# A change to a kernel

A Trainium2 kernel in raw Bass. Each change is traced through the code before it is run; then its result is given, and at the end why.

## The inputs

From the reference program:

~~~python
D_MODEL = 1024
BATCH = 1
SEQ = 256
DEPTH = 2
GRID_W = 64
CTX_LEN = 256
EPS = 1e-6
ROPE_BASE = 10000.0
QBLOCK = 128
N_MOD = 6
MLA_HEADS = 4
MLA_Q_RANK = 256
MLA_KV_RANK = 128
MLA_NOPE = 64
MLA_ROPE = 32
MLA_V = 64
MLA_SCALE = (MLA_NOPE + MLA_ROPE) ** -0.5
SWA_HEADS = 4
SWA_KV_HEADS = 2
SWA_HEAD_DIM = 64
SWA_WINDOW = 128
SWA_SCALE = SWA_HEAD_DIM ** -0.5
DIFF_HEADS = 4
DIFF_QK = 32
DIFF_V = 64
DIFF_SCALE = DIFF_QK ** -0.5
POOL_WINDOWS = (2, 4, 8, 16)
POOL_GROUP = 64
MIX_A = MLA_HEADS * MLA_V
MIX_B = SWA_HEADS * SWA_HEAD_DIM
MIX_C = DIFF_HEADS * DIFF_V
MIX_D = len(POOL_WINDOWS) * POOL_GROUP
D_MIX = MIX_A + MIX_B + MIX_C + MIX_D
IN_SIZES = (MLA_Q_RANK, MLA_KV_RANK, MLA_ROPE,
            SWA_HEADS * SWA_HEAD_DIM, SWA_KV_HEADS * SWA_HEAD_DIM, SWA_KV_HEADS * SWA_HEAD_DIM,
            2 * DIFF_HEADS * DIFF_QK, 2 * DIFF_HEADS * DIFF_QK, DIFF_HEADS * DIFF_V,
            MIX_D)
D_IN = sum(IN_SIZES)
N_EXPERT_GROUPS = 4
D_EXPERT = 512
def setup_inputs(seed: int = 0) -> dict:
    key = jax.random.key(seed)
    ks = jax.random.split(key, 24)
    f32 = jnp.float32
    def nrm(k, shape, scale):
        return jax.random.normal(k, shape, f32) * scale
    return {
        "x": nrm(ks[0], (BATCH, SEQ, D_MODEL), 1.0),
        "c": nrm(ks[1], (BATCH, D_MODEL), 1.0),
        "ctx": nrm(ks[2], (BATCH, CTX_LEN, D_MODEL), 1.0),
        "c_ctx": nrm(ks[3], (D_MODEL,), 1.0),
        "ada_w": nrm(ks[4], (DEPTH, D_MODEL, N_MOD * D_MODEL), 0.5 * D_MODEL ** -0.5),
        "ada_b": nrm(ks[5], (DEPTH, N_MOD * D_MODEL), 0.02),
        "norm_g": 1.0 + nrm(ks[6], (DEPTH, 4, D_MODEL), 0.05),
        "w_in": nrm(ks[7], (DEPTH, D_MODEL, D_IN), D_MODEL ** -0.5),
        "mla_q_gain": 1.0 + nrm(ks[8], (DEPTH, MLA_Q_RANK), 0.05),
        "mla_kv_gain": 1.0 + nrm(ks[9], (DEPTH, MLA_KV_RANK), 0.05),
        "mla_w_uq": nrm(ks[10], (DEPTH, MLA_Q_RANK, MLA_HEADS * (MLA_NOPE + MLA_ROPE)), MLA_Q_RANK ** -0.5),
        "mla_w_ukv": nrm(ks[11], (DEPTH, MLA_KV_RANK, MLA_HEADS * (MLA_NOPE + MLA_V)), MLA_KV_RANK ** -0.5),
        "swa_sink": nrm(ks[12], (DEPTH, SWA_HEADS), 0.5),
        "diff_lambda": nrm(ks[13], (DEPTH, 4, DIFF_QK), 0.1),
        "diff_subln": 1.0 + nrm(ks[14], (DEPTH, DIFF_V), 0.05),
        "pool_w": nrm(ks[15], (DEPTH, len(POOL_WINDOWS), POOL_GROUP, POOL_GROUP), POOL_GROUP ** -0.5),
        "pool_scale": 1.0 + nrm(ks[16], (DEPTH, MIX_D), 0.1),
        "w_out": nrm(ks[17], (DEPTH, D_MIX, D_MODEL), D_MIX ** -0.5),
        "router_gw": nrm(ks[18], (DEPTH, D_MODEL, N_EXPERT_GROUPS), D_MODEL ** -0.5),
        "router_gb": nrm(ks[19], (DEPTH, N_EXPERT_GROUPS), 0.01),
        "router_ew": nrm(ks[20], (DEPTH, D_MODEL, N_EXPERTS), D_MODEL ** -0.5),
        "router_eb": nrm(ks[21], (DEPTH, N_EXPERTS), 0.01),
        "exp_w_gu": nrm(ks[22], (DEPTH, N_EXPERTS, D_MODEL, 2 * D_EXPERT), D_MODEL ** -0.5),
        "exp_w_down": nrm(ks[23], (DEPTH, N_EXPERTS, D_EXPERT, D_MODEL), D_EXPERT ** -0.5),
    }
def setup_inputs(seed=0):
    import zlib
    import numpy as np
    out = dict(_drawn_inputs(seed))
    spreads = {}
    factors = {'mla_kv_gain': 8.0,
     'swa_sink': 64.0,
     'router_gb': 3.499,
     'diff_subln': 5.161,
     'router_eb': 5.585}
    for name, (base, spread) in spreads.items():
        noise = np.random.default_rng([zlib.crc32(name.encode()), seed]).standard_normal(out[name].shape)
        drawn = base * np.exp(spread * noise) if base else spread * noise
        out[name] = jnp.asarray(drawn.astype(out[name].dtype))
    for name, factor in factors.items():
        out[name] = (out[name] * factor).astype(out[name].dtype)
    return out
~~~

## The kernel

This version passes the check below. Parts that the changes do not touch are left out, as marked.

~~~python
import concourse.bass as bass
from concourse import mybir
from contextlib import ExitStack
import numpy as np
F32 = mybir.dt.float32
BF16 = mybir.dt.bfloat16
I32 = mybir.dt.int32
ALU = mybir.AluOpType
ACT = mybir.ActivationFunctionType
AX = mybir.AxisListType
ds = bass.ds
P = 128
D = 1024
KD = D // P
SEQ = 256
NTOK = 512
DEPTH = 2
# ... lines 18 to 25 left out
DIFF_QK = 32
DIFF_SCALE = DIFF_QK ** -0.5
N_EXP, N_GRP, PER_GRP, F_EXP = 16, 4, 4, 512
BLK = 32
MORE = NTOK // BLK - 1
QUADS = P // BLK
MAXBLK = (2 * NTOK + N_EXP * (BLK - 1)) // BLK
COLS = MAXBLK + 3
# ... lines 34 to 39 left out
CST = {}
def constants():
    cols, parts = 0, []
    def put(name, a):
        nonlocal cols
        full = np.zeros((P, a.shape[1]), np.float32)
        full[:a.shape[0]] = a
        CST[name] = (cols, cols + a.shape[1])
        cols += a.shape[1]
        parts.append(full)
# ... lines 50 to 58 left out
        row = np.repeat(np.arange(rows), GRID_W).astype(np.float32)
# ... lines 60 to 86 left out
    put("earlier", np.tile((np.arange(4)[None, :] < np.arange(4)[:, None]).reshape(1, 16), (P, 1)))
    for layer, tiles in ((0, 4), (1, 2)):
        put(f"within{layer}", np.tile(np.arange(16 * tiles) % tiles > 0, (P, 1)))
    put("count", np.tile(np.arange(64), (P, 1)))
    put("quad", np.arange(P)[:, None] // BLK)
    for layer, tiles in ((0, 4), (1, 2)):
        put(f"token{layer}", QUADS * np.tile(np.arange(P)[:, None] + P * np.arange(tiles)[None], (1, 2)))
    half = (np.arange(P) // DIFF_QK) % 2
# ... lines 95 to 100 stand in the diff
    def __init__(self, nc, ctx, known):
        self.nc, self.ctx, self.known = nc, ctx, known
        self.sems, self.count, self.where, self.bank_of = {}, {}, {}, {}
    def sem(self, name):
        if name not in self.sems:
            self.sems[name] = self.ctx.enter_context(self.nc.semaphore(name))
        return self.sems[name]
    def mark(self, family, *keys, by=1):
        self.count[family] = self.count.get(family, 0) + by
        for key in keys:
            assert key not in self.where, key
            self.where[key] = (family, self.count[family])
        return self.sem(family), by
    def name(self, family, key):
        self.where[key] = (family, self.count[family])
    def at(self, *key):
        if self.known is None:
            return self.sem("unknown"), 1
        family, n = self.known.where[key]
        return self.sem(family), n
    def bank(self, *job):
        return (self.known or self).bank_of.get(job, 0)
def hybrid_block(nc, A, out, known=None):
    ctx = ExitStack()
    with ctx:
        M = Marks(nc, ctx, known)
        mark, at, sem = M.mark, M.at, M.sem
        def sb(name, shape, dt=F32):
            return ctx.enter_context(nc.sbuf_tensor(name, shape, dt))
        def scratch(name, shape, dt=F32):
            return nc.dram_tensor(name, shape, dt, kind="Internal").ap()
        h_rows = [scratch(f"h_rows{L}", (NTOK if L == 0 else SEQ, D)) for L in range(DEPTH)]
# ... lines 133 to 138 stand in the diff
        x_tok = sb("x_tok", [P, 4, D])
        hT = sb("hT", [P, KD, NTOK])
        R1 = sb("R1", [P, 4 * D])
        rows = R1[:, :].rearrange("p (t d) -> p t d", t=4)
        mixT = hT
        spare_w = sb("spare_w", [P, 4 * D])
        def part(region, lo, n, s=None, **kw):
            a = region[:, lo:lo + n]
            return a.rearrange(s, **kw) if s else a
# ... lines 148 to 171 left out
        gate3_row = [part(W[0], s * D, D) for s in range(2)]
        ya = [part(R1 if i < 2 else spare_w, i % 2 * 2 * D, D) for i in range(4)]
        yb = [part(R1 if i < 2 else spare_w, (i % 2 * 2 + 1) * D, D) for i in range(4)]
        lat = sb("lat", [P, 4 * NTOK])
# ... lines 176 to 178 left out
        y_sb = [part(lat, i * 256, 256) for i in range(2)]
# ... lines 180 to 194 left out
        cst = sb("cst", [P, CST["loaded"][1]])
# ... lines 196 to 223 left out
        st = sb("st", [P, 8, 8])
# ... lines 225 to 233 left out
        rs = sb("rs", [P, 40, 4])
        r4 = sb("r4", [P, 2, 4, 4])
        vals = sb("vals", [P, 2, 64])
        spos = sb("spos", [P, 8], I32)
        spos_t = sb("spos_t", [P, 2, 8], I32)
        spos_f = sb("spos_f", [P, 2, 8])
# ... lines 240 to 247 stand in the diff
        T_NB, T_START, T_CUM, T_TOTAL = 0, 16, 32, 48
        psum = ctx.enter_context(nc.psum_tensor("psum", [P, 8, 512], F32))
        RING, B_SUM, B_ADA = range(6), 6, 7
        def C(name, rows_=P):
            a, b = CST[name]
            return cst[0:rows_, a:b]
        ident = C("ident")
        inv_count = C("inv_count").rearrange("p (j t) -> p j t", j=2)
# ... lines 256 to 261 left out
        def tiles(L):
            return q_tokens(L) // P
# ... lines 264 to 282 left out
        for L in range(DEPTH):
# ... lines 284 to 334 left out
        def _(pe):
            last_read = {}
# ... lines 337 to 342 left out
            def take(*job, banks=RING):
                bank = min(banks, key=lambda x: taken.get(x, -1))
                reuse(bank, ("read",) + job)
                M.bank_of[job] = bank
                return psum[:, bank, :]
# ... lines 348 to 374 left out
                def tile(name, w, t, lo, hi):
                    col, _ = TILES[name]
                    m, p0 = (MLA_ROPE, MLA_NOPE) if name == "kr" else (P, 0)
                    for k in range(KD):
                        if name in ("cq0", "ckv"):
                            for s in range(lo // SEQ, hi // SEQ):
                                pe.wait_ge(*at("h", L, s, k))
                        if name in ("bq0", "bq1"):
                            for b in range(2):
                                c0 = b * P + int(name[2]) * 64
                                mm = nc.tensor.matmul(t[64 * b:64 * b + 64, lo:hi], w[:, k, c0:c0 + 64], hT[:, k, lo:hi],
                                                      start=(k == 0), stop=(k == KD - 1), skip_group_check=True)
                        else:
                            mm = nc.tensor.matmul(t[p0:p0 + m, lo:hi], w[:, k, col:col + m], hT[:, k, lo:hi],
                                                  start=(k == 0), stop=(k == KD - 1))
                    return mm
# ... lines 391 to 397 left out
                            tile(name, w, take(name, L), 0, SEQ).then_inc(*mark(S, ("filled", name, L)))
# ... lines 399 to 543 left out
                        nc.tensor.transpose(t[0:64, 0:P], row_src[:, :], ident).then_inc(*mark(S, ("filled", "rowT", L)))
# ... lines 545 to 590 left out
            def out_diff(L, tt):
                pe.wait_ge(*at("mixT", L, tt))
                for half in range(2):
# ... lines 594 to 598 left out
                    mm.then_inc(*mark(f"pe_out{L}", ("filled", "ot", L, tt, half), *used))
            def turn_out(L, tt):
                for half in range(2):
                    pe.wait_ge(*at("x", L, 1, tt, half))
# ... lines 603 to 606 left out
                    mm.then_inc(*mark(f"pe_out{L}", ("filled", "xt", L, tt, half)))
            def logits(L, tt):
# ... lines 609 to 613 left out
                mm.then_inc(*mark(f"pe_out{L}", ("filled", "lg", L, tt)))
# ... lines 615 to 632 left out
            def route(L):
                S, nt = f"pe_route{L}", q_tokens(L) // P
                pe.wait_ge(*at("chosen", L))
                t = take("rk", L)
                n = 16 * nt
                nc.tensor.matmul(t[:, 0:n], C("before"), chosen[:, 0:n], start=True, stop=False)
                nc.tensor.matmul(t[:, 0:n], ones[:, :], prefix[:, 0:n], start=False, stop=True)
                nc.tensor.matmul(t[:, n:n + 16], ones[:, :], prefix[:, 0:n].rearrange("p (e t) -> p e t", t=nt)[:, :, nt - 1], start=True, stop=True)\
                    .then_inc(*mark(S, ("filled", "rk", L)))
                pe.wait_ge(*at("slot_hot", L))
# ... lines 643 to 657 stand in the diff
                    pe.wait_ge(x_ready, g + 1)
                    for k in range(KD):
                        w = w_gu[place][k // 4]
                        if landed is not None and k % 4 == 0:
                            pe.wait_ge(sem(f"w_{('lo', 'hi')[k // 4]}{place}"), landed)
                            pe.sem_inc(sem("pe_hold"), 1)
                        for j in range(QUADS):
                            mm = nc.tensor.matmul(gu_ps[BLK * j:BLK * j + BLK, 0:256], xgT[:, k, :], w[:, k % 4, j, :, :],
# ... lines 666 to 669 left out
                def down(g, place):
                    pe.wait_ge(y_copied, g + 1)
                    pe.sem_inc(sem("pe_hold"), 1)
                    pe.wait_ge(actT_ready, g + 1)
                    for b in range(4):
                        for j in range(QUADS):
                            mm = nc.tensor.matmul(y_ps[BLK * j:BLK * j + BLK, 0:256], actT[:, b, :], w_dn[place][:, b, j * 256:(j + 1) * 256],
                                                  start=(b == 0), stop=(b == 3), skip_group_check=True)
                    mm.then_inc(y_done, 1)
                pe.wait_ge(*at("tab", L))
                def expert(triple, place, first=False):
                    before = L * uses(place)
                    n_blocks = pe.value_load(tabs[L][0:1, ds(triple * 3 + (T_NB + place), 1)], min_val=1, max_val=MORE + 1)
                    start = pe.value_load(tabs[L][0:1, ds(triple * 3 + (T_START + place), 1)], min_val=0, max_val=MAXBLK)
                    landed = (triple + (before + 1)) * 16
# ... lines 685 to 696 stand in the diff
                    for place in range(3):
                        expert(triple, place)
                expert(N_EXP // 3, 0)
                total = pe.value_load(tabs[L][0:1, T_TOTAL:T_TOTAL + 1], min_val=N_EXP, max_val=MAXBLK)
# ... lines 701 to 706 stand in the diff
                for kk in range(KD // 2):
                    t = take("yT", L, s, kk)
                    for i in range(2):
                        k = 2 * kk + i
                        for tt in range(2):
                            mm = nc.tensor.transpose(t[:, (2 * i + tt) * P:(2 * i + tt + 1) * P],
                                                     yb[2 * s + tt][:, k * P:(k + 1) * P], ident)
                    mm.then_inc(*mark(S, ("filled", "yT", L, s, kk)))
            S0 = "pe_start"
            pe.wait_ge(*at("soon"))
            for tt in range(4):
                pe.wait_ge(*at("xs", 0, tt))
            for k in range(KD):
# ... lines 720 to 722 left out
                mm.then_inc(*mark(S0, ("filled", "x0", k)))
# ... lines 724 to 728 left out
            nc.tensor.transpose(t[:, P:P + 96], bias_rows[0:96, :], ident[0:96, 0:96])\
                .then_inc(*mark(S0 + "_vec", ("filled", "vec")))
# ... lines 731 to 734 left out
            for L in range(DEPTH):
                if L:
                    pe.wait_ge(*at("banks_out", L - 1))
                    turn_combined("pe_comb", L, 0)
                project(L)
                latent_projections(L)
                mix(L)
# ... lines 742 to 747 stand in the diff
        @block.scalar
        def _(act):
            a = nc.scalar.activation
            squared = {}
            def square(S, tag, k, src, n, buf):
# ... lines 753 to 755 left out
                a(sq[buf][:, 0:n], src, ACT.Square).then_inc(*mark(S, ("sq", tag, k)))
            def finish_rstd(S, tag, last, span, width, free, bank=B_SUM):
# ... lines 758 to 764 left out
                a(rstd[:, lo:hi], rstd[:, lo:hi], ACT.Exp, scale=-0.5).then_inc(*mark(S, ("rstd", tag)))
            def norm_stats(L, tt, junk):
                S = f"act_norm{L}{tt}"
                a(junk, x_tok[:, tt, :], ACT.Square, accum_out=rs[:, 26, tt:tt + 1]).then_inc(*mark(S, ("x_sq", L, tt)))
                act.wait_ge(*at("x_sq", L, tt))
                a(rs[:, 28, tt:tt + 1], rs[:, 26, tt:tt + 1], ACT.Ln, scale=1.0 / D, bias=C("eps")).then_inc(*mark(S, ("x_ln", L, tt)))
                act.wait_ge(*at("x_ln", L, tt))
                a(rs[:, 29, tt:tt + 1], rs[:, 28, tt:tt + 1], ACT.Exp, scale=-0.5).then_inc(*mark(S, ("x_rstd", L, tt)))
            def half_stats(S, key, col, tt, src, between=None):
                c = [rs[:, col + i, tt:tt + 1] for i in range(5)]
                a(rstd[:, :], src(0), ACT.Square, accum_out=c[0]).then_inc(*mark(S, (key, "sq", 0)))
# ... lines 776 to 778 left out
                a(c[1], c[0], ACT.Identity, scale=1.0 / D, bias=C("eps")).then_inc(*mark(S, (key, "part")))
                a(rstd[:, :], src(1), ACT.Square, accum_out=c[2]).then_inc(*mark(S, (key, "sq", 1)))
                act.wait_ge(*at(key, "sq", 1))
                a(c[3], c[2], ACT.Ln, scale=1.0 / D, bias=c[1]).then_inc(*mark(S, (key, "ln")))
                act.wait_ge(*at(key, "ln"))
                a(c[4], c[3], ACT.Exp, scale=-0.5).then_inc(*mark(S, (key, "rstd")))
            def modulate_combined(L, s):
                S = f"act_mod{L}{s}"
                act.wait_ge(*at("amp", L, 0))
                for kk in range(KD // 2):
                    src = read(act, "yT", L, s, kk)
                    for i in range(2):
                        k = 2 * kk + i
                        a(hT[:, k, s * SEQ:(s + 1) * SEQ], src[:, i * SEQ:(i + 1) * SEQ], ACT.Identity,
                          scale=amp[L][:, 0, k, s:s + 1], bias=mod[L][:, k, s:s + 1])\
                            .then_inc(*mark(S, ("h", L, s, k), *([("read", "yT", L, s, kk)] if i else [])))
            def copy(S, dst, job, n=NTOK, lo=0, hi=P, scale=1.0, keys=()):
                src = read(act, *job)[lo:hi, 0:n]
                a(dst, src, ACT.Copy, scale=scale).then_inc(*mark(S, ("read", *job), *keys))
# ... lines 798 to 839 left out
            def mix(L):
# ... lines 841 to 843 left out
                def softmax(u):
# ... lines 845 to 852 left out
                    for v in range(2 if kind == "diff" else 1):
                        if v == 1 and U[u - 1][0] == "diff":
                            act.wait_ge(*at("prob", L, u - 1))
                        a((prob[u % (AHEAD + 1)] if v == 0 else prob2)[:, 0:nk], read(act, "s", L, u, v)[:, 0:nk], ACT.Exp,
                          bias=s_[:, v:v + 1], accum_out=s_[:, 2 + v:3 + v])\
# ... lines 858 to 861 left out
                def probs_out(u):
# ... lines 863 to 865 left out
                    if u >= 2:
                        act.wait_ge(*at("filled", "o", L, u - 2))
# ... lines 868 to 891 left out
            def diff_rstd(L, q):
                S = f"act_mix{L}"
                act.wait_ge(*at("dsum", L, q))
                a(dstat[:, q, 4:8], dstat[:, q, 0:4], ACT.Ln, scale=1.0 / 64, bias=C("eps")).then_inc(*mark(S, ("dln", L, q)))
                act.wait_ge(*at("dln", L, q))
                a(dstat[:, q, 8:12], dstat[:, q, 4:8], ACT.Exp, scale=-0.5).then_inc(*mark(S, ("drstd", L, q)))
            def merge_diff(L, q):
                src = read(act, "mT", L, "diff", q)[:, 0:2 * P].rearrange("p (j c) -> p j c", j=2)
                a(mixT[:, 4:6, q * P:(q + 1) * P], src, ACT.Copy).then_inc(*mark(f"act_mix{L}", ("read", "mT", L, "diff", q), ("mixT", L, q)))
            def project_out(L):
# ... lines 902 to 904 left out
                def x_half(tt):
                    def src(half):
                        act.wait_ge(*at("x", L, 1, tt, half))
                        return x_tok[:, tt, half * 512:half * 512 + 512]
                    return src
                def evict(tt):
                    src = read(act, "xt", L, tt, 0).rearrange("p (k t) -> p k t", k=4)
                    a(hT[:, 0:4, tt * P:(tt + 1) * P], src, ACT.Copy).then_inc(*mark(S, ("read", "xt", L, tt, 0), ("xT", L, tt, 0)))
# ... lines 913 to 924 left out
                    else:
                        half_stats(S, ("x2", L, tt), 32, tt, x_half(tt), lambda: evict(n - 1))
            def route(L):
                S, nt = f"act_route{L}", tiles(L)
                act.wait_ge(*at("g_shift", L))
# ... lines 930 to 935 stand in the diff
                def silu(g):
                    act.wait_ge(gu_done, g + 1)
# ... lines 938 to 943 stand in the diff
                    for j in range(QUADS):
                        act.dma_start(y_rows[ds(n * BLK - BLK, BLK), j * 256:(j + 1) * 256], y_sb[par][BLK * j:BLK * j + BLK, :])\
# ... lines 946 to 953 stand in the diff
                silu(1)
                y_out(1, 0)
                with act.Fori(1, (total + 1) >> 1) as pair:
                    for par in range(2):
                        g = pair * 2 + par
                        silu(g)
                        y_out(g, 1 - par)
                with act.If((total & 1) < 1):
                    y_out(total, 1)
                act.sem_inc(sem("hold_act"), 1)
            def combine(L):
                S, nt = f"act_comb{L}", tiles(L)
# ... lines 966 to 975 stand in the diff
                    if L == 0:
                        for tt in (2 * s, 2 * s + 1):
                            act.wait_ge(*at("x", L, 2, tt))
                            norm_stats(1, tt, ya[tt])
                        modulate_combined(1, s)
            act.preload_act_table_set(LN_EXP)
            with nc.allow_non_contiguous_dma(reason="small vectors"):
                act.dma_start(c_sb[:, 0, :], A["c"].rearrange("o (p k) -> p (o k)", p=P)).then_inc(*mark("dma_c", by=16))
                act.dma_start(c_sb[:, 1, :], A["c_ctx"].rearrange("(p k) -> p k", p=P)).then_inc(*mark("dma_c", ("c",), by=16))
                lo, hi = CST["soon"]
                act.dma_start(cst[:, lo:hi], A["constants"][:, lo:hi]).then_inc(*mark("dma_soon", ("soon",), by=16))
                for i, (lo, src) in enumerate([
# ... lines 988 to 991 left out
                    act.dma_start(vec_rows[lo:lo + src.shape[0], :], src).then_inc(*mark("dma_vec", by=16))
                act.dma_start(bias_rows[0:96, :], A["ada_b"].rearrange("l (m p) -> (l m) p", p=P))\
                    .then_inc(*mark("dma_vec", ("vec_rows",), by=16))
            def rest_of_loads():
                with nc.allow_non_contiguous_dma(reason="small vectors"):
                    _, lo = CST["soon"]
                    act.wait_ge(*at("staged", item_no[("in", 0, 0)]))
                    act.dma_start(cst[:, lo:], A["constants"][:, lo:CST["loaded"][1]]).then_inc(*mark("dma_const", ("const",), by=16))
                    small_weights(act, 0, "dma_small0")
                    for L in range(DEPTH):
                        for dst, src in ((rt_b[:, L, 0:4], A["router_gb"][L]), (rt_b[:, L, 4:20], A["router_eb"][L]),
# ... lines 1003 to 1005 left out
                            act.dma_start(dst, src.partition_broadcast(P)).then_inc(*mark("dma_rows", by=16))
                        M.name("dma_rows", ("rows", L))
            act.wait_ge(*at("c"))
            a(c_t[:, :, :], c_sb[:, :, :], ACT.Exp, scale=-1.0).then_inc(*mark("act_start", ("c_exp",)))
# ... lines 1010 to 1020 left out
            for L in range(DEPTH):
# ... lines 1022 to 1025 left out
                if L == 0:
                    act.wait_ge(*at("lam_dots"))
                    a(dlp[:, :, :, 0:1].rearrange("p a b c -> p (a b c)"), dls[:, :], ACT.Exp).then_inc(*mark("act_lam", ("lam_exp",)))
# ... lines 1029 to 1036 left out
        def _(v):
            tt_, ts, stt = nc.vector.tensor_tensor, nc.vector.tensor_scalar, nc.vector.scalar_tensor_tensor
# ... lines 1039 to 1186 left out
            def add_out(L):
# ... lines 1188 to 1202 left out
                    nc.vector.tensor_copy(hT[:, 4:8, tt * P:(tt + 1) * P], src).then_inc(*mark(S, ("read", "xt", L, tt, 1), ("xT", L, tt, 1)))
                def scale(tt):
# ... lines 1205 to 1225 left out
            def route(L):
                S, nt = f"v_route{L}", q_tokens(L) // P
                n = [0]
                def step(ins, *keys):
                    n[0] += 1
                    ins.then_inc(*mark(S, ("step", L, n[0]), *keys))
                    v.wait_ge(*at("step", L, n[0]))
                ne, m = 16 * nt, 5 * nt
                v.wait_ge(*at("read", "lg", L, nt - 1))
# ... lines 1235 to 1237 left out
                tt_(tied4, other, own, ALU.is_equal).then_inc(*mark(S, ("tied", L)))
                tt_(over4, other, own, ALU.is_gt).then_inc(*mark(S, ("over", L)))
                v.wait_ge(*at("tied", L))
                tied16 = tied[:, 0:16 * m].rearrange("p (m c) -> p m c", c=16)
                tt_(tied16, tied16, C("earlier").unsqueeze(1).to_broadcast([P, m, 16]), ALU.mult).then_inc(*mark(S, ("tied_earlier", L)))
# ... lines 1243 to 1251 left out
                for which in range(2):
                    ts(at_most[:, 0:ne], rank[:, 4 * nt:20 * nt], float(which), None, ALU.is_equal).then_inc(*mark(S, ("ranked", L, which)))
# ... lines 1254 to 1265 left out
                step(nc.vector.tensor_copy(spos[:, 0:2 * nt].rearrange("p (w t) -> p w t", w=2), rs[:, 11:13, 0:nt]), ("spos", L))
                n2 = 2 * nt
                ts(spos_t[:, 0, 0:n2], spos[:, 0:n2], BLK - 1, None, ALU.bitwise_and)
                step(ts(spos_t[:, 1, 0:n2], spos[:, 0:n2], 5, None, ALU.logical_shift_right))
                step(nc.vector.tensor_copy(spos_f[:, :, 0:n2], spos_t[:, :, 0:n2]))
                tt_(place_hot[:, 0:n2, :], spos_f[:, 0, 0:n2].unsqueeze(2).to_broadcast([P, n2, BLK]),
                    C("count")[:, 0:BLK].unsqueeze(1).to_broadcast([P, n2, BLK]), ALU.is_equal).then_inc(*mark(S, ("place_hot", L)))
# ... lines 1273 to 1285 stand in the diff
                step(red(s1(0), g_, AX.X, ALU.max))
                step(tt_(r4[:, 0, 0:nt, :], g_, s1(0).unsqueeze(2).to_broadcast([P, nt, 4]), ALU.subtract), ("g_shift", L))
                e_ = lg[:, 4 * nt:20 * nt].rearrange("p (g t j) -> p t g j", g=4, t=nt)
                for which in range(2):
                    step(tt_(vals[:, which, 0:ne].rearrange("p (t g j) -> p t g j", g=4, t=nt), e_,
                             picked[:, which, 0:ne].rearrange("p (t g j) -> p t g j", g=4, t=nt), ALU.mult))
                step(red(rs[:, 1:3, 0:nt], vals[:, :, 0:ne].rearrange("p w (t e) -> p w t e", t=nt), AX.X, ALU.add))
                step(tt_(s1(6), s1(2), s1(1), ALU.subtract), ("top_diff", L))
                v.wait_ge(*at("g_exp", L))
                step(red(s1(3), r4[:, 1, 0:nt, :], AX.X, ALU.add))
                step(nc.vector.reciprocal(s1(4), s1(3)))
                v.wait_ge(*at("top_exp", L))
                step(ts(s1(5), s1(7), 1.0, None, ALU.add))
# ... lines 1299 to 1304 stand in the diff
                def x_turn(par):
                    nc.vector.transpose(xgT[:, :, :].rearrange("p k s -> p (k s)"), xg[par]).then_inc(x_ready, 1)
                def block(g, par):
                    v.wait_ge(sem(f"gathered{1 - par}{L}"), ((g + 1) >> 1) * 16 + 16)
                    v.sem_inc(sem("v_hold"), 1)
                    v.wait_ge(gu_done, g + 1)
                    x_turn(1 - par)
                    v.wait_ge(silu_ready, g + 1)
                    tt_(act_rows.rearrange("p (b r) -> p r b", b=4), silu_g.rearrange("p (r b) -> p r b", b=4),
                        psum[:, 1, P:2 * P].rearrange("p (r b) -> p r b", b=4), ALU.mult).then_inc(act_ready, 1)
                    if not isinstance(g, int) or g:
                        v.wait_ge(y_done, g)
                        v.sem_inc(sem("v_hold"), 1)
# ... lines 1318 to 1320 left out
                total = v.value_load(tabs[L][0:1, T_TOTAL:T_TOTAL + 1], min_val=N_EXP, max_val=MAXBLK)
                v.sem_inc(act_ready, 1)
# ... lines 1323 to 1329 left out
                v.wait_ge(x_ready, ((total + 1) >> 1) * 2 + 1)
                nc.vector.memset(rs[:, 31, 0:1], 0.0).then_inc(*mark(f"v_comb{L}", ("banks_out", L)))
            def combine(L):
                S, nt = f"v_comb{L}", tiles(L)
                def add(tt):
                    v.wait_ge(*at("ya", L, tt))
                    ts(ya[tt], ya[tt], rs[:, 9, tt:tt + 1], None, ALU.mult).then_inc(*mark(S, ("y1", L, tt)))
                    v.wait_ge(*at("y1", L, tt))
                    v.wait_ge(*at("yb", L, tt))
                    stt(ya[tt], yb[tt], rs[:, 10, tt:tt + 1], ya[tt], ALU.mult, ALU.add).then_inc(*mark(S, ("y_sum", L, tt)))
                def add_to_x(tt):
                    v.wait_ge(*at("gate3_row", L, tt // 2))
                    v.wait_ge(*at("y_rstd", L, tt))
                    stt(ya[tt], ya[tt], rs[:, 22, tt:tt + 1], gate3_row[tt // 2], ALU.mult, ALU.mult).then_inc(*mark(S, ("y_norm", L, tt)))
# ... lines 1344 to 1349 stand in the diff
                        add(tt)
                    for tt in pair:
                        add_to_x(tt)
                    if L == 0:
                        for tt in pair:
                            scale_rows(S, 1, tt, yb[tt])
            def scale_rows(S, L, tt, dst):
                v.wait_ge(*at("x_rstd", L, tt))
                ts(dst, x_tok[:, tt, :], rs[:, 29, tt:tt + 1], None, ALU.mult).then_inc(*mark(S, ("xs", L, tt)))
            def shared_rows():
                S = "v_rows"
                v.wait_ge(*at("rows", DEPTH - 1))
# ... lines 1362 to 1369 left out
                red(dls[:, :], dlp[:, :, :, :].rearrange("p l a c -> p (l a) c"), AX.X, ALU.add).then_inc(*mark(S, ("lam_dots",)))
# ... lines 1371 to 1377 left out
            ts(c_t[:, :, :], c_t[:, :, :], 1.0, None, ALU.add).then_inc(*mark(S0, ("c1",)))
# ... lines 1379 to 1382 left out
            tt_(silu_c[:, :, 0:2].rearrange("p k s -> p s k"), c_sb[:, :, :], c_t[:, :, :], ALU.mult).then_inc(*mark(S0, ("silu_c",)))
# ... lines 1384 to 1392 left out
            nc.vector.tensor_copy(ada_bT[:, :], t[:, P:P + 96]).then_inc(*mark(S0, ("read", "vec")))
# ... lines 1394 to 1413 left out
        def _(g_):
            gt = nc.gpsimd.tensor_tensor
            def cosines(L):
                S = f"g_rope{L}"
                order = ["kr", "bk", "bq0", "bq1", "qa0", "qa1", "qa2", "qa3", "dq0", "dk0", "dq1", "dk1"]
                for n, name in enumerate(order):
# ... lines 1420 to 1425 left out
                    gt(rope_c[n % 2][lo:hi, :], x, C("cos_" + kind)[lo:hi, :], ALU.mult).then_inc(*mark(S, ("x_cos", L, name)))
            def pooling(L, j):
                S, ns = f"g_pool{L}", q_tokens(L) // SEQ
                n = [0]
                def step(ins, *keys):
                    n[0] += 1
                    ins.then_inc(*mark(S, ("pstep", L, j, n[0]), *keys))
                    g_.wait_ge(*at("pstep", L, j, n[0]))
# ... lines 1434 to 1450 left out
            def vectors(L):
                S = f"g_vec{L}"
                g_.wait_ge(*at("amp", L, 2))
                if L:
                    g_.wait_ge(*at("filled", "rowT", L - 1))
# ... lines 1456 to 1460 left out
                if L:
                    g_.wait_ge(*at("filled", "lg", L - 1, tiles(L - 1) - 1))
# ... lines 1463 to 1467 left out
                g_.dma_start(vec_out[L], row_sb[0:64, :]).then_inc(*mark(f"dma_vec_out{L}", ("vec_out", L), by=16))
                g_.wait_ge(*at("vec_out", L))
            def vector_row(L, which, s, dst, key):
                src = vec_out[L].rearrange("(j k) p -> j (k p)", k=KD)[2 * which + s]
                g_.dma_start(dst, src.partition_broadcast(P)).then_inc(*mark(f"dma_{key}{L}{s}", (key, L, s), by=16))
            def route(L):
                S, nt = f"g_route{L}", tiles(L)
                g_.wait_ge(*at("roped", L, "dk1"))
                vector_row(L, ROW_GATE1, 0, gate1_row, "gate1_row")
                g_.wait_ge(*at("sq_used", ("ckv", L), 0))
# ... lines 1478 to 1483 stand in the diff
                        vector_row(L, ROW_GATE1, 1, gate1_row, "gate1_row")
                        vector_row(L, ROW_AMP2, 1, amp2_row, "amp2_row")
                    if tt:
                        g_.wait_ge(*at("h_stored", L, tt - 1))
                    g_.wait_ge(*at("shift2_row", L, tt // 2))
                    dst = h_out.rearrange("p (a k r) -> p a k r", a=QUADS, k=KD)
                    gt(dst, h_scaled[tt % 2].rearrange("p (a r k) -> p a k r", k=KD, a=QUADS),
                       shift2_row.rearrange("p (a r k) -> p a k r", k=KD, a=QUADS), ALU.add).then_inc(*mark(S, ("h_tile", L, tt)))
                    g_.wait_ge(*at("h_tile", L, tt))
                    g_.dma_start(h_rows[L][tt * P:(tt + 1) * P, :], h_out).then_inc(*mark(f"dma_h{L}{tt}", ("h_stored", L, tt), by=16))
                    if tt == 1 and nt > 2:
                        vector_row(L, ROW_SHIFT2, 1, shift2_row, "shift2_row")
            def experts(L):
                x_ready, col_ready = sem(f"x_ready{L}"), sem(f"col_ready{L}")
                h_parts = h_rows[L].rearrange("t (a c) -> (t a) c", a=QUADS)
                g_.wait_ge(*at("slots", L))
                for tt in range(tiles(L)):
                    g_.wait_ge(*at("h_stored", L, tt))
                def gather(g, par):
                    nc.gpsimd.tensor_copy(slot_col[:, par:par + 1], slots[:, ds(g, 1)]).then_inc(col_ready, 1)
                    g_.wait_ge(col_ready, g + 1)
# ... lines 1505 to 1512 stand in the diff
                with g_.Fori(0, pairs) as pair:
                    for par in range(2):
# ... lines 1515 to 1522 stand in the diff
                    vector_row(L, ROW_GATE3, s, gate3_row[s], "gate3_row")
                for par in range(2):
                    g_.wait_ge(sem(f"y_stored{par}{L}"), ((total + (1 - par)) >> 1) * (16 * QUADS) + 16 * QUADS)
                g_.sem_inc(sem("hold"), 1)
                g_.wait_ge(*at("banks_out", L))
                for tt in range(q_tokens(L) // P):
                    for which, dst in ((0, ya[tt]), (1, yb[tt])):
                        g_.indirect_dma_start(dst, None, y_rows,
                                              bass.IndirectOffsetOnAxis(ap=spos[:, which * (q_tokens(L) // P) + tt:which * (q_tokens(L) // P) + tt + 1], axis=0))\
                            .then_inc(*mark(f"dma_y{L}{tt}{which}", ("yb" if which else "ya", L, tt), by=16))
            g_.wait_ge(*at("staged", item_no[("in", 0, 3)]))
            lo, hi = CST["zeros"]
            for half in range(2):
                g_.dma_start(y_rows.rearrange("(p n) (h d) -> p n h d", p=P, h=2)[:, :, half, :],
                             A["constants"][:, lo:hi].unsqueeze(1).to_broadcast([P, y_rows.shape[0] // P, D // 2]))\
                    .then_inc(*mark("dma_y_zero", ("y_zero", half), by=16))
# ... lines 1539 to 1547 left out
        def _(sp):
            def load(n):
# ... lines 1550 to 1555 left out
                sp.dma_start(dst, stage_source(it)).then_inc(*mark(f"dma_stage{buf}", ("staged", n), by=16))
# ... lines 1557 to 1565 left out
            sp.dma_start(x_tok[:, 0:2, :], A["x"][0].rearrange("(t p) d -> p t d", p=P)).then_inc(*mark("dma_x0", ("x_rows", 0), by=16))
            sp.dma_start(x_tok[:, 2:4, :], A["ctx"][0].rearrange("(t p) d -> p t d", p=P)).then_inc(*mark("dma_x1", ("x_rows", 1), by=16))
            load(0)
            for L in range(DEPTH):
                lo, hi = (1, n_stage0) if L == 0 else (n_stage0, len(items))
                if L:
                    cum = sp.value_load(tabs[L - 1][0:1, T_CUM + N_EXP - 3:T_CUM + N_EXP - 2], min_val=1, max_val=MAXBLK)
                    for n, done in enumerate(DONE.values()):
                        sp.wait_ge(sem(f"{done}{L - 1}"), cum)
                        sp.sem_inc(sem("sp_hold"), 1)
# ... lines 1576 to 1581 left out
                sp.wait_ge(*at("filled", "o", L, len(units(L)) - 1))
                sp.wait_ge(*at("filled", "pool", L, 1))
# ... lines 1584 to 1589 left out
                sp.wait_ge(*at("filled", "lg", L, tiles(L) - 1))
# ... lines 1591 to 1629 left out
~~~

## The check

Each version is built for the chip and then run in the instruction-level simulator with its race detector on. The run must end, and the outputs must be finite and agree with the reference within bounds. A version can fail by a data race, a semaphore race, a deadlock, NaN or inf, wrong values, a read of memory that it has not written, or a refusal by the build. The simulator fills memory that was never written with NaN and refuses most reads of bytes that still belong to an earlier tile. The race detector takes semaphore waits and drains, with what follows from them, as order. Queue order serves between TensorE's matmuls and transposes, except in the row-tile case below; on another engine it does not order a compute instruction's write after an earlier compute instruction's read, whatever the distance. It also counts as data races, when nothing orders them, two engines on one PSUM bank and 32-partition quadrant, reads included; two matmuls from different row tiles of one tiling mode into one bank and quadrant; and two Pool instructions in which different Q7 cores both read or both write the same 16 partitions, the cores being counted from each operand's start partition. A wait on an engine's compute instruction covers its earlier compute instructions. Most reads of SBUF or PSUM bytes last written under another tensor's name are refused, padding included.

## Change 1, to the kernel above

~~~diff
--- before.py
+++ after.py
@@ -95,6 +95,7 @@
     put("parity", np.stack([1 - half, half], 1))
     CST["loaded"] = (0, cols)
     put("zeros", np.zeros((P, D // 2)))
+    put("tokens", np.tile(QUADS * np.arange(SEQ), (P, 1)))
     return np.concatenate(parts, 1)
 CONSTANTS = constants()
 class Marks:
@@ -133,6 +134,7 @@
         y_rows = scratch("y_rows", (BLK * (MAXBLK + 1), D))
         vec_out = [scratch(f"vec_out{L}", (8 * KD, P)) for L in range(DEPTH)]
         ROW_GATE1, ROW_AMP2, ROW_GATE3, ROW_SHIFT2 = range(4)
+        LAST = DEPTH - 1
         EXP_W = 12 * D
         W = [sb(f"weights{i}", [P, EXP_W]) for i in range(2)]
         stage = [W[i // 3][:, i % 3 * 4 * D:(i % 3 + 1) * 4 * D] for i in range(6)]
@@ -240,8 +242,14 @@
         chosen = sb("chosen", [P, 64])
         over, tied = (part(lat, i * 320, 320) for i in range(2))
         at_most, pos_of = part(lat, 640, 64), part(lat, 704, 2 * 64, "p (w c) -> p w c", w=2)
-        place_hot = part(lat, 0, 8 * BLK, "p (i s) -> p i s", i=8)
+        place_hot, slot_hot = (part(lat, i * 8 * BLK, 8 * BLK, "p (i s) -> p i s", i=8) for i in range(2))
         block_id = part(lat, 3 * NTOK, 8 * COLS, "p (i b) -> p i b", i=8)
+        block_w = part(lat, 3 * NTOK + 4 * COLS + 4, 4 * COLS, "p (i b) -> p i b", i=4)
+        tokens, hot = (part(x_tok[:, 2, :], i * SEQ, SEQ) for i in range(2))
+        slot_pair = part(x_tok[:, 2, :], 2 * SEQ, 2 * COLS, "p (v b) -> p v b", v=2)
+        pair_col = part(x_tok[:, 2, :], 2 * SEQ + 2 * COLS, 2)
+        gate3_last = x_tok[:, 3, :]
+        ACC = range(4, 8)
         slots = sb("slots", [P, COLS], I32)
         slot_col = sb("slot_col", [P, 2], I32)
         tabs = [sb(f"tab{L}", [P, 64], I32) for L in range(DEPTH)]
@@ -643,15 +651,41 @@
                 t = take("st", L)
                 for i in range(2 * nt):
                     for a in range(QUADS):
-                        mm = nc.tensor.matmul(t[BLK * a:BLK * a + BLK, 0:COLS], place_hot[:, i, :], block_id[:, i, :],
+                        mm = nc.tensor.matmul(t[BLK * a:BLK * a + BLK, 0:COLS], slot_hot[:, i, :], block_id[:, i, :],
                                               start=(i == 0), stop=(i == 2 * nt - 1), skip_group_check=True)
                 mm.then_inc(*mark(S, ("filled", "st", L)))
+                if L == LAST:
+                    pe.wait_ge(*at("block_w", L))
+                    t = take("sw", L)
+                    for i in range(2 * nt):
+                        for a in range(QUADS):
+                            mm = nc.tensor.matmul(t[BLK * a:BLK * a + BLK, 0:COLS], place_hot[:, i, :], block_w[:, i, :],
+                                                  start=(i == 0), stop=(i == 2 * nt - 1), skip_group_check=True)
+                    mm.then_inc(*mark(S, ("filled", "sw", L)))
             def experts(L):
                 for bank in (1, 3):
                     pe.wait_ge(*at(*last_read[bank]))
                 gu_ps, y_ps = psum[:, 1, :], psum[:, 3, :]
                 x_ready, act_ready, actT_ready = sem(f"x_ready{L}"), sem(f"act_ready{L}"), sem(f"actT_ready{L}")
                 gu_done, y_done, y_copied = sem(f"gu_done{L}"), sem(f"y_done{L}"), sem(f"y_copied{L}")
+                scattered, hot_ready = sem("scattered"), sem("hot_ready")
+                if L == LAST:
+                    pe.wait_ge(*at("hot_zero"))
+                    for bank in ACC:
+                        pe.wait_ge(*at(*last_read[bank]))
+                        mm = nc.tensor.matmul(psum[:, bank, :], hot[:, 0:P], cst[:, 0:512], start=True, stop=True, skip_group_check=True)
+                    mm.then_inc(scattered, 1)
+                def scatter(g):
+                    if L < LAST:
+                        return
+                    pe.wait_ge(hot_ready, g + 1)
+                    pe.sem_inc(sem("pe_hold"), 1)
+                    pe.wait_ge(y_copied, g + 2)
+                    for tt, a in ((0, 0), (0, 2), (1, 1), (1, 3), (1, 0), (1, 2), (0, 1), (0, 3)):
+                        q = slice(BLK * a, BLK * a + BLK)
+                        mm = nc.tensor.matmul(psum[:, ACC[2 * tt + a // 2], a % 2 * 256:(a % 2 + 1) * 256], hot[q, tt * P:(tt + 1) * P], y_sb[0][q, :],
+                                              start=False, stop=True, skip_group_check=True, tile_position=(BLK * a, 0))
+                    mm.then_inc(scattered, 1)
                 def gate_up(g, place, landed=None):
                     pe.wait_ge(act_ready, g + 1)
                     pe.sem_inc(sem("pe_hold"), 1)
@@ -685,12 +719,14 @@
                     gate_up(start, place, landed)
                     if not first:
                         down(start - 1, (place + 2) % 3)
+                        scatter(start - 1)
                     pe.wait_ge(sem(f"w_dn{place}"), landed)
                     pe.sem_inc(sem("pe_hold"), 1)
                     with pe.If(n_blocks > 1):
                         with pe.Fori(start + 1, start + n_blocks) as g:
                             gate_up(g, place)
                             down(g - 1, place)
+                            scatter(g - 1)
                 for place in range(3):
                     expert(0, place, first=(place == 0))
                 with pe.Fori(1, N_EXP // 3) as triple:
@@ -701,6 +737,10 @@
                 down(total - 1, 0)
                 pe.wait_ge(y_done, total)
                 pe.sem_inc(gu_done, 1)
+                if L == LAST:
+                    scatter(total - 1)
+                    pe.wait_ge(scattered, total + 1)
+                    pe.sem_inc(*mark("pe_acc", ("acc",)))
             def turn_combined(S, L, s):
                 for tt in (2 * s, 2 * s + 1):
                     pe.wait_ge(*at("xs", L, tt))
@@ -742,6 +782,8 @@
                 project_out(L)
                 route(L)
                 experts(L)
+        def by_token(tt):
+            return psum[:, ACC[2 * tt]:ACC[2 * tt] + 2, :]
         def read(eng, *job):
             eng.wait_ge(*at("filled", *job))
             return psum[:, M.bank(*job), :]
@@ -930,6 +972,8 @@
                 a(r4[:, 1, 0:nt, :], r4[:, 0, 0:nt, :], ACT.Exp).then_inc(*mark(S, ("g_exp", L)))
                 act.wait_ge(*at("top_diff", L))
                 a(rs[:, 7, 0:nt], rs[:, 6, 0:nt], ACT.Exp).then_inc(*mark(S, ("top_exp", L)))
+                if L == LAST:
+                    copy(S, slot_pair[:, 1, :], ("sw", L), COLS)
             def experts(L):
                 gu_done, silu_ready = sem(f"gu_done{L}"), sem(f"silu_ready{L}")
                 y_done, y_copied = sem(f"y_done{L}"), sem(f"y_copied{L}")
@@ -938,6 +982,9 @@
                     a(silu_g, psum[:, 1, 0:P], ACT.Silu).then_inc(silu_ready, 1)
                 def y_out(n, par):
                     act.wait_ge(y_done, n)
+                    if L == LAST:
+                        a(y_sb[0], psum[:, 3, 0:256], ACT.Copy).then_inc(y_copied, 1)
+                        return
                     act.wait_ge(sem(f"y_stored{par}{L}"), ((n + 1) >> 1) * (16 * QUADS))
                     a(y_sb[par], psum[:, 3, 0:256], ACT.Copy).then_inc(y_copied, 1)
                     act.wait_ge(y_copied, n + 1)
@@ -946,8 +993,9 @@
                             .then_inc(sem(f"y_stored{par}{L}"), 16)
                 act.wait_ge(*at("tab", L))
                 act.wait_ge(*at("y_zero", 1))
-                for par in range(2):
-                    act.sem_inc(sem(f"y_stored{par}{L}"), 16 * QUADS)
+                if L < LAST:
+                    for par in range(2):
+                        act.sem_inc(sem(f"y_stored{par}{L}"), 16 * QUADS)
                 act.sem_inc(y_copied, 1)
                 total = act.value_load(tabs[L][0:1, T_TOTAL:T_TOTAL + 1], min_val=N_EXP, max_val=MAXBLK)
                 silu(0)
@@ -966,10 +1014,22 @@
                 def y_stats(tt):
                     act.wait_ge(*at("y_sum", L, tt))
                     a(yb[tt], ya[tt], ACT.Square, accum_out=rs[:, 20, tt:tt + 1]).then_inc(*mark(S, ("y_sq", L, tt)))
+                    y_rstd(tt)
+                def y_rstd(tt):
                     act.wait_ge(*at("y_sq", L, tt))
                     a(rs[:, 21, tt:tt + 1], rs[:, 20, tt:tt + 1], ACT.Ln, scale=1.0 / D, bias=C("eps")).then_inc(*mark(S, ("y_ln", L, tt)))
                     act.wait_ge(*at("y_ln", L, tt))
                     a(rs[:, 22, tt:tt + 1], rs[:, 21, tt:tt + 1], ACT.Exp, scale=-0.5).then_inc(*mark(S, ("y_rstd", L, tt)))
+                if L == LAST:
+                    act.wait_ge(*at("acc"))
+                    for tt in range(nt):
+                        if tt:
+                            act.wait_ge(*at("y_gated", tt))
+                        a(yb[tt].rearrange("p (b c) -> p b c", b=2), by_token(tt), ACT.Square, accum_out=rs[:, 20, tt:tt + 1])\
+                            .then_inc(*mark(S, ("y_sq", L, tt)))
+                    for tt in range(nt):
+                        y_rstd(tt)
+                    return
                 for s in range(nt // 2):
                     for tt in (2 * s, 2 * s + 1):
                         y_stats(tt)
@@ -1273,13 +1333,17 @@
                 tt_(block_id[:, 0:n2, :], spos_f[:, 1, 0:n2].unsqueeze(2).to_broadcast([P, n2, COLS]),
                     C("count")[:, 0:COLS].unsqueeze(1).to_broadcast([P, n2, COLS]), ALU.is_equal).then_inc(*mark(S, ("block_id", L)))
                 v.wait_ge(*at("place_hot", L))
-                tt_(place_hot[:, 0:n2, :], place_hot[:, 0:n2, :], C(f"token{L}").unsqueeze(2).to_broadcast([P, n2, BLK]), ALU.mult)\
+                tt_(slot_hot[:, 0:n2, :], place_hot[:, 0:n2, :], C(f"token{L}").unsqueeze(2).to_broadcast([P, n2, BLK]), ALU.mult)\
                     .then_inc(*mark(S, ("slot_hot", L)))
                 for off, src in ((T_NB, nb32[:, 1:17]), (T_START, start32[:, 0:16]), (T_CUM, start32[:, 1:17]), (T_TOTAL, start32[:, 16:17])):
                     ins = ts(tabs[L][:, off:off + src.shape[1]], src, 1.0 / BLK, None, ALU.mult)
                 step(ins, ("tab", L))
                 t = read(v, "st", L)
-                ts(slots[:, :], t[:, 0:COLS], C("quad"), None, ALU.add).then_inc(*mark(S, ("read", "st", L), ("slots", L)))
+                if L == LAST:
+                    ts(slots[:, :], t[:, 0:COLS], C("quad"), None, ALU.add).then_inc(*mark(S, ("slots", L)))
+                    nc.vector.tensor_copy(slot_pair[:, 0, :], t[:, 0:COLS]).then_inc(*mark(S, ("read", "st", L)))
+                else:
+                    ts(slots[:, :], t[:, 0:COLS], C("quad"), None, ALU.add).then_inc(*mark(S, ("read", "st", L), ("slots", L)))
                 def s1(i):
                     return rs[:, i, 0:nt]
                 g_ = lg[:, 0:4 * nt].rearrange("p (t g) -> p t g", t=nt)
@@ -1299,6 +1363,10 @@
                 step(nc.vector.reciprocal(s1(8), s1(5)))
                 step(tt_(s1(9), s1(8), s1(4), ALU.mult))
                 step(tt_(s1(10), s1(9), s1(7), ALU.mult), ("weights", L))
+                if L == LAST:
+                    w = rs[:, 9:11, 0:nt].unsqueeze(3).to_broadcast([P, 2, nt, COLS])
+                    step(tt_(block_w[:, 0:n2, :].rearrange("p (w t) b -> p w t b", w=2), block_id[:, 0:n2, :].rearrange("p (w t) b -> p w t b", w=2), w, ALU.mult),
+                         ("block_w", L))
             def experts(L):
                 x_ready, gu_done, silu_ready = sem(f"x_ready{L}"), sem(f"gu_done{L}"), sem(f"silu_ready{L}")
                 act_ready, actT_ready, y_done = sem(f"act_ready{L}"), sem(f"actT_ready{L}"), sem(f"y_done{L}")
@@ -1344,6 +1412,19 @@
                     v.wait_ge(*at("y_norm", L, tt))
                     dst = x_tok[:, tt, :] if L == 0 else ya[tt]
                     tt_(dst, ya[tt], x_tok[:, tt, :], ALU.add).then_inc(*mark(S, ("x", L, 2, tt)))
+                if L == LAST:
+                    v.wait_ge(*at("acc"))
+                    v.wait_ge(*at("gate3_row", L, 0))
+                    for tt in reversed(range(nt)):
+                        if tt < nt - 1:
+                            v.wait_ge(*at("y_sq", L, tt))
+                        tt_(ya[tt].rearrange("p (b c) -> p b c", b=2), by_token(tt), gate3_last.rearrange("p (b c) -> p b c", b=2), ALU.mult)\
+                            .then_inc(*mark(S, ("y_gated", tt)))
+                    for tt in range(nt):
+                        v.wait_ge(*at("y_gated", tt))
+                        v.wait_ge(*at("y_rstd", L, tt))
+                        stt(ya[tt], ya[tt], rs[:, 22, tt:tt + 1], x_tok[:, tt, :], ALU.mult, ALU.add).then_inc(*mark(S, ("x", L, 2, tt)))
+                    return
                 for s in range(nt // 2):
                     pair = (2 * s, 2 * s + 1)
                     for tt in pair:
@@ -1478,6 +1559,13 @@
                 vector_row(L, ROW_SHIFT2, 0, shift2_row, "shift2_row")
                 g_.wait_ge(*at("filled", "o", L, len(units(L)) - 1))
                 vector_row(L, ROW_AMP2, 0, amp2_row, "amp2_row")
+                if L == LAST:
+                    for tt in (2, 3):
+                        g_.wait_ge(*at("xs", L, tt))
+                    lo, hi = CST["tokens"]
+                    g_.dma_start(tokens, A["constants"][:, lo:hi]).then_inc(*mark("dma_tokens", ("tokens",), by=16))
+                    vector_row(L, ROW_GATE3, 0, gate3_last, "gate3_row")
+                    nc.gpsimd.memset(hot, 0.0).then_inc(*mark("g_hot", ("hot_zero",)))
                 for tt in range(nt):
                     g_.wait_ge(*at("h_scaled", L, tt))
                     if tt == 1 and nt > 2:
@@ -1505,8 +1593,19 @@
                     g_.sem_inc(sem("hold"), 1)
                     g_.indirect_dma_start(xg[par], None, h_parts, bass.IndirectOffsetOnAxis(ap=slot_col[:, par:par + 1], axis=0))\
                         .then_inc(sem(f"gathered{par}{L}"), 16)
+                def spread(g):
+                    nc.gpsimd.tensor_copy(pair_col, slot_pair[:, :, ds(g, 1)].squeeze(2)).then_inc(sem("pair_ready"), 1)
+                    g_.wait_ge(sem("pair_ready"), g + 1)
+                    g_.sem_inc(sem("hold"), 1)
+                    g_.wait_ge(sem("scattered"), g + 1)
+                    g_.sem_inc(sem("hold"), 1)
+                    nc.gpsimd.tensor_scalar(hot, tokens, pair_col[:, 0:1], pair_col[:, 1:2], ALU.is_equal, ALU.mult).then_inc(sem("hot_ready"), 1)
                 gather(0, 0)
                 gather(1, 1)
+                if L == LAST:
+                    g_.wait_ge(*at("read", "sw", L))
+                    g_.wait_ge(*at("read", "st", L))
+                    g_.wait_ge(*at("tokens"))
                 g_.wait_ge(*at("tab", L))
                 total = g_.value_load(tabs[L][0:1, T_TOTAL:T_TOTAL + 1], min_val=N_EXP, max_val=MAXBLK)
                 pairs = (total + 1) >> 1
@@ -1515,8 +1614,12 @@
                         g_.wait_ge(x_ready, pair * 2 + (par + 1))
                         g_.sem_inc(sem("hold"), 1)
                         gather(pair * 2 + (par + 2), par)
+                        if L == LAST:
+                            spread(pair * 2 + par)
                 for par in range(2):
                     g_.wait_ge(sem(f"gathered{par}{L}"), pairs * 16 + 16)
+                if L == LAST:
+                    return
                 g_.wait_ge(sem(f"lo_done{L}"), total)
                 g_.sem_inc(sem("hold"), 1)
                 for s in range(tiles(L) // 2):
~~~

### Trace

1. Hunks in order.
- Constants: `tokens` (256 columns, 4·token) appended after `zeros`.
- `LAST = 1`.
- New views: `slot_hot` (lat 256..512), `block_w` (lat), `tokens`, `hot`, `slot_pair`, `pair_col` in `x_tok[:,2]`, `gate3_last` = `x_tok[:,3]`, `ACC` = banks 4..7.
- PE route: "st" reads `slot_hot`; new "sw" matmuls.
- PE experts: zeroing matmuls into ACC, `scatter` with row-tiled matmuls, semaphores `scattered`, `hot_ready`, mark "acc".
- `by_token(tt)`: two banks per tile.
- ACT: copy of "sw" to `slot_pair[:,1]`; `y_out` copies into `y_sb[0]` only; no `y_stored` priming; combine reads PSUM.
- DVE: `slot_hot`, `slot_pair[:,0]`, `block_w`, new combine.
- Pool: `tokens` and `gate3_last` DMAs, memset of `hot`, `spread`, early return.

2. Layout. MAXBLK = (1024+496)//32 = 47, COLS = 50. `block_id` spans lat 1536..1936; layer 1 uses n2 = 4 rows, 1536..1736. `block_w` spans 1740..1940 < 2048, disjoint from the used rows. In `x_tok[:,2]`: tokens 0..256, hot 256..512, slot_pair 512..612, pair_col 612..614. The Pool writes there follow `g_.wait_ge(*at("xs", L, tt))` for tt 2, 3, which comes after the last printed reads of those rows. The layout holds.

3. Can ACT overwrite `y_sb[0]` while the scatter reads it? The old `y_stored` wait is gone for L = 1. `y_out(n)` waits `y_done >= n`, raised by `down(n-1)`. PE order is down(0), scatter(0), gate_up, down(1), scatter(1). ACT's copy for block 1 waits on down(1), issued after scatter(0). A wait on an engine's compute instruction covers its earlier compute instructions, so scatter(0) has finished reading. In the other direction, `y_copied` is primed to 1, and `y_out(g+1)` brings it to g+2, which `scatter(g)` waits for. Both directions are ordered.

4. `hot` and `pair_col`. `scattered` is 1 after the zeroing, g+2 after scatter(g). `spread(g)` waits `scattered >= g+1`: g = 0 needs the zeroing, g = 5 needs scatter(4). `scatter(g)` waits `hot_ready >= g+1`. With odd total, say 21, pairs = 11, and the last spread is g = 21: it waits 22, which scatter(20) gives. Column 21 < 50. No hang there.
Is the copy into `pair_col` in `spread(g+1)` ordered after the `tensor_scalar` of `spread(g)` that reads it? Nothing inside `spread` waits before the copy. In between stand `wait_ge(x_ready, g+2)` and `gather(g+3)`, whose `wait_ge(col_ready, g+4)` waits on a Pool `tensor_copy` issued after that `tensor_scalar`. That wait covers the earlier instruction. Both use all 128 partitions from 0, so the same Q7 cores touch the same partitions. Closed by the `col_ready` wait.

5. Deadlock chain. `spread(g)` follows `x_ready >= g+1` and scatter(g-1). DVE `block(g)` needs gather g+1, issued in Pool trip g-1 before `spread(g-1)`, so DVE does not depend on that spread. PE's scatter(g-1) comes after gate_up(g) and down(g-1). It needs spread(g-1), which needs scatter(g-2) and `x_ready >= g`, both earlier. gate_up(g+1) needs x_turn of g+1, which needs gather g+1, issued in trip g-1 after spread(g-2). No cycle appears.

6. Zeroing and accumulation. Each ACC bank waits `last_read[bank]`; the matmul `hot[:,0:P]` (zeros) × `cst[:,0:512]` with start=True writes all 512 columns on 128 partitions, sets all written-bits and stores 0, provided those constants are finite. Later matmuls with start=False add. The size of `cst` is in lines left out. The "sw" bank comes from RING (0..5); banks 1 and 3 are waited at the top of `experts`, 4 and 5 by the ACC loop.

7. The scatter matmuls. Each contracts over 32 partitions, `q = BLK*a..`, with `tile_position=(BLK*a, 0)`, so a is the row tile, and the output covers all 128 partitions. Bank = ACC[2·tt + a//2], columns by a % 2:
- (0,0): bank 4, row tile 0, columns 0..256
- (0,2): bank 5, row tile 2
- (1,1): bank 6, row tile 1, columns 256..512
- (1,3): bank 7, row tile 3
- (1,0): bank 6, row tile 0, columns 0..256
- (1,2): bank 7, row tile 2
- (0,1): bank 4, row tile 1
- (0,3): bank 5, row tile 3

Does anything order two row tiles that write one bank? Bank 6 is written by row tile 1 (third matmul) and row tile 0 (fifth), on all four quadrants. Between them there is no wait, no drain and no increment; only the eighth carries `then_inc(scattered, 1)`. The Trainium skill, "PSUM — Partial Sum Buffer", states that different row tiles cannot access one bank at the same time, that software must synchronise them, and that disjoint columns of the same bank and quadrant still collide. All eight matmuls are in one tiling mode (32 rows, 128 columns). The ordering of the list only spaces the pairs by two or six instructions, and the check does not accept queue order across row tiles. The pair (1,1)/(1,0) on bank 6 is an unordered conflict, as are banks 7, 4 and 5. It occurs at scatter(0) of layer 1 on every schedule.

8. Does the build object earlier? Operands of each scatter matmul start at partition 32a, matching the tile position; fp32 operands, N = 256 within a bank. The Pool `tensor_scalar` has SBUF operands only, both pointer scalars fp32, all starting at partition 0. The DVE `tt_` in combine takes one PSUM input and one SBUF input. The ACT Square reads two banks through a [P,2,512] view of the `psum` tensor, inside its row. The `block_w` product uses three free dims. Whether the builder accepts the keyword `tile_position`, the row tile at partition 96 or `squeeze` on a dynamic slice is not settled by the printed lines. No SBUF tensor is added.

9. Route marks. ACT's `copy` of "sw" waits on "filled sw", which follows `block_w`, which follows "weights", itself after `top_exp`, issued earlier on ACT. "st" and "sw" get separate banks through `take`. `slot_hot` overlaps `over`/`tied`, which earlier `step` waits on DVE retire, as for `place_hot`. Pool waits on "read sw", "read st" and "tokens" before the first spread.

10. Combine. After "acc", ACT reads banks 4–5 while DVE reads 6–7; then ACT waits `y_gated 1` and DVE waits `y_sq 0` before swapping. The banks stay apart. Empty slots carry weight 0 from `place_hot × block_w`, so they add nothing to token 0.

11. Weighing. Steps 3 to 6, 9 and 10 close. Step 7 does not: two row tiles write bank 6 and its quadrants with no wait, certain on the first scatter, before any value reaches the output. A refusal over the tile position is possible but has no support in the printed lines. The forecast is a PSUM bank conflict reported as a data race.

Verdict before the run: it fails with a data race (chance of passing: 10 in 100).

### Result

The version failed with a data race.

~~~text
PsumBankConflict: PSUM bank conflict (core 0): PE WRITE(psum) and the earlier PE WRITE(psum) both use PSUM bank 6, partitions 0-31, and nothing orders them: the earlier instruction is PE instruction #3663 and engine PE is only synchronized with PE instructions through #3660. PSUM collision: two Tensor Engine matmuls from different row tiles (stationary operands at SBUF partitions 32 and 0, tiling mode 32x128) write the same PSUM bank quadrant (partitions 0-127 and 0-127) without ordering. The PE array runs different row tiles of one tiling mode concurrently; on trn2 this is NRT error 1004 (PSUM_COLLISION) at 4 or more fp32 columns per matmul and silently wrong sums at 1-2 columns.
Prior Instruction I-3743 :  PE Matmult out=[dt.float32@psum_set+3328:[[4096, 128], [1, 256]]] in=[dt.float32@lat_set+65536:[[2048, 32], [1, 256]], dt.float32@x_tok_set+133504:[[4096, 32], [1, 128]]] start_tensor_calc=False stop_tensor_calc=True tile_size=(32, 128) tile_position=(32, 0) 
Current Instruction I-3745 :  PE Matmult out=[dt.float32@psum_set+3072:[[4096, 128], [1, 256]]] in=[dt.float32@lat_set:[[2048, 32], [1, 256]], dt.float32@x_tok_set+2432:[[4096, 32], [1, 128]]] start_tensor_calc=False stop_tensor_calc=True tile_size=(32, 128) tile_position=(0, 0) 
~~~

## Trying a fix

Step 7 found this: in bank 6, `(1, 1)` is prior I-3743, #3663, row tile 32, offset 3328; `(1, 0)` is current I-3745, row tile 0, offset 3072. PE is synchronized only through #3660. One semaphore wait between the list's halves separates all four bank pairs and keeps the combine's bank split.

~~~diff
--- before.py
+++ after.py
@@ -682,5 +682,8 @@
                     pe.sem_inc(sem("pe_hold"), 1)
                     pe.wait_ge(y_copied, g + 2)
-                    for tt, a in ((0, 0), (0, 2), (1, 1), (1, 3), (1, 0), (1, 2), (0, 1), (0, 3)):
+                    for n, (tt, a) in enumerate(((0, 0), (0, 2), (1, 1), (1, 3), (1, 0), (1, 2), (0, 1), (0, 3))):
+                        if n == 4:
+                            mm.then_inc(sem("scatter_half"), 1)
+                            pe.wait_ge(sem("scatter_half"), g + 1)
                         q = slice(BLK * a, BLK * a + BLK)
                         mm = nc.tensor.matmul(psum[:, ACC[2 * tt + a // 2], a % 2 * 256:(a % 2 + 1) * 256], hot[q, tt * P:(tt + 1) * P], y_sb[0][q, :],
~~~

Each half now writes banks 4 to 7 once. The fourth matmul's increment brings `scatter_half` to `g + 1`, and its wait covers the first half. The next scatter is already ordered through `scattered` and `hot_ready`, and its increment follows this wait, so no semaphore race or new cycle appears. One semaphore is added. The remaining risk is a fault in the later blocks or the combine, which the first failure hid and whose left-out buffers cannot be checked. Chance of passing: 77 in 100.

The patched version passed the check.

The run confirms that the wait on `scatter_half` removes the conflict and that no further fault shows in the check; the patched version was not run on a chip. It cures the fault: the two matmuls for each bank now lie on either side of a completed increment. It gives up the overlap of the list's fifth matmul onward with its first four. The bank layout, `by_token` and the combine stay as the change wrote them.

## Why change 1 failed

The deciding rule is in the Trainium skill, "PSUM — Partial Sum Buffer": different row tiles of one tiling mode must not write one bank and quadrant without synchronisation, even in disjoint columns. At 256 columns a chip is exposed too (not run). Before the change, `gate_up` and `down` read all 128 partitions of `xgT` and `actT` and set `BLK * j` only on the output, so their matmuls were column tiles in different quadrants.

The trace in hindsight. Step 7 decided it: its table of eight matmuls holds, and so does its finding that spacing in the list gives no order. The result settles the doubts of step 8: the build accepted `tile_position`, the row tile at partition 96 and `squeeze` on the dynamic slice. Step 6 rested on left-out lines for the size of `cst`; the zeroing matmuls ran before the conflict, and the patched version keeps them unchanged. Step 9's separate banks for "st" and "sw" rested on `reuse` and `taken`, which are left out. The waits closed in steps 3 to 5 and the bank split of step 10 stand unchanged in the patched version, which passed.

To carry over. When a change adds matmuls that contract over a row tile of the array, tabulate bank and quadrant against row tile for the matmuls of one tiling mode that neither a wait that covers the earlier matmul nor a drain separates. Among these, each bank and quadrant may see only one row tile; disjoint columns or a few instructions of spacing do not separate them.
